# A change to a kernel

A Trainium2 kernel in Tile. Each change is traced through the code before it is run; then its result is given, and at the end why.

## The inputs

From the reference program:

~~~python
D_MODEL = 2048
BATCH = 1
SEQ = 256
DEPTH = 2
N_A_LAYERS = DEPTH // 2
N_B_LAYERS = DEPTH - N_A_LAYERS
RMS_EPS = 1e-6
E_A = D_MODEL
POOL_WINDOWS = (2, 4, 8, 16)
N_POOL_GROUPS = len(POOL_WINDOWS)
POOL_GROUP_DIM = E_A // N_POOL_GROUPS
HEAD_DIM = 128
HEADS_PER_GROUP = D_MODEL // HEAD_DIM
DILATED_PAIRS = ((128, 1), (512, 4), (2048, 16))
N_DIL_GROUPS = len(DILATED_PAIRS)
E_B = HEADS_PER_GROUP * HEAD_DIM
ROPE_THETA = 10000.0
NEG_INF = -1e30
N_A_LAYERS_2 = DEPTH // 2
N_B_LAYERS_2 = DEPTH - N_A_LAYERS_2
GM_WIDTH = 2 * D_MODEL
GM_GROUPS = 16
GM_GROUP_DIM = GM_WIDTH // GM_GROUPS
CHUNK = 128
N_HEADS = 16
QK_NOPE_DIM = 128
QK_ROPE_DIM = 64
V_HEAD_DIM = 128
Q_LORA_RANK = 512
KV_LORA_RANK = 512
ATTN_WIDTH = N_HEADS * V_HEAD_DIM
Q_BLOCK = 128
EPS = 1e-6
_drawn_inputs = setup_inputs
def setup_inputs(seed=0):
    out = dict(first_inputs(seed))
    for name, value in second_inputs(seed + 1).items():
        if name != "x":
            out[name + "_2"] = value
    return out
def setup_inputs(seed=0):
    import zlib
    import numpy as np
    out = dict(_drawn_inputs(seed))
    spreads = {}
    factors = {'norm_kv': 3.822,
     'norm_b': 3.725,
     'ada_b_2': 3.884,
     'norm_g_2': 8.0,
     'a_ln_g_2': 8.0,
     'a_ln_b_2': 8.0,
     'a_b_s_2': 3.958,
     'kv_ada_b_2': 8.0,
     'kv_norm_g_2': 8.0,
     'kv_g_kva_2': 23.758,
     'kv_g_kn_2': 24.285,
     'kv_g_kr_2': 27.996,
     'b_g_qa_2': 8.0,
     'b_g_qn_2': 26.569,
     'b_g_qr_2': 30.241}
    for name, (base, spread) in spreads.items():
        noise = np.random.default_rng([zlib.crc32(name.encode()), seed]).standard_normal(out[name].shape)
        drawn = base * np.exp(spread * noise) if base else spread * noise
        out[name] = __import__('jax').numpy.asarray(drawn.astype(out[name].dtype))
    for name, factor in factors.items():
        out[name] = (out[name] * factor).astype(out[name].dtype)
    return out
~~~

## The kernel

This version passes the check below. Parts that the changes do not touch are left out, as marked.

~~~python
import math
from contextlib import ExitStack
import numpy as np
import concourse.bass as bass
import concourse.tile as tile
from concourse import mybir
from concourse._compat import with_exitstack
F32 = mybir.dt.float32
F32R = mybir.dt.float32r
AF = mybir.ActivationFunctionType
OP = mybir.AluOpType
AX = mybir.AxisListType
PSUM = bass.MemoryType.PSUM
P = 128
D = 2048
S = 256
T = 2
NB = 512
KT = D // P
# ... lines 20 to 23 left out
CK = 2
# ... lines 25 to 40 left out
def tile_kernel(ctx: ExitStack, tc: tile.TileContext, A: dict, out: bass.AP):
    ctx.enter_context(tc.manual_schedule())
    nc = tc.nc
    act, dve, pe, pool, sp = nc.scalar, nc.vector, nc.tensor, nc.gpsimd, nc.sync
    const = ctx.enter_context(tc.tile_pool(name="const", bufs=1))
    big = ctx.enter_context(tc.tile_pool(name="big", bufs=6))
    wp = ctx.enter_context(tc.tile_pool(name="wp", bufs=5))
    t4 = ctx.enter_context(tc.tile_pool(name="t4", bufs=4))
    t2 = ctx.enter_context(tc.tile_pool(name="t2", bufs=11))
    st = ctx.enter_context(tc.tile_pool(name="st", bufs=20))
    acc_p = ctx.enter_context(tc.tile_pool(name="acc", bufs=4, space=PSUM))
    tr_p = ctx.enter_context(tc.tile_pool(name="tr", bufs=2, space=PSUM))
    scx = ExitStack()
    sc_p = scx.enter_context(tc.tile_pool(name="sc", bufs=1, space=PSUM))
# ... lines 55 to 64 left out
    def T2(name, dt=F32):
        return t2.tile([P, NB], dt, tag="t2", name=name)
# ... lines 67 to 69 left out
        return const.tile([P, 2048], F32, tag="pc", name=name)
    def acc(name):
        return acc_p.tile([P, NB], F32, tag="acc", name=name)
    def trp(name):
        return tr_p.tile([P, 4, P], F32, tag="tr", name=name)
    uid = [0]
    def nm(s):
        uid[0] += 1
        return f"{s}_{uid[0]}"
    PLAN = []
    def plan(W, n0, K=KT, nn=NB, wk0=0, first=(), k0=0):
        k, i = k0, 0
        while k < K:
            n = first[i] if i < len(first) else min(CK, K - k)
            kk = (wk0 + k) % CK
            PLAN.append((W[n0 // nn, (wk0 + k) // CK, :, kk:kk + n, :], n, nn))
            k += n
            i += 1
    def spans(cuts):
        return list(zip((0, *cuts), (*cuts, KT)))
    def plan_pair(W0, n0, W1, n1, *cuts):
        for ka, kb in spans(cuts):
            plan(W0, n0, kb, k0=ka)
            plan(W1, n1, kb, k0=ka)
    w_in_a, w_grp_a, w_out_a = A["w_in_a"], A["w_grp_a"], A["w_out_a"]
    w_in_b, w_out_b = A["w_in_b"], A["w_out_b"]
    a_w_in, a_w_out = A["a_w_in_2"], A["a_w_out_2"]
    b_w_in, w_uq, w_ukv, w_out2 = A["b_w_in_2"], A["b_w_uq_2"], A["kv_w_ukv_2"], A["b_w_out_2"]
# ... lines 98 to 108 left out
    for W in (A["w_k"], A["w_v"]):
        for hq in range(4):
# ... lines 111 to 113 left out
    for g, hq in L1:
# ... lines 115 to 120 left out
    for half in range(2):
# ... lines 122 to 125 left out
        for j in range(4):
            plan(a_w_out, j * NB, wk0=half * KT)
    plan(b_w_in, 0)
    plan(A["w_dkv"], 0)
    PLAN.append((A["w_dkr"], KT, 64))
    plan(b_w_in, NB)
    L3 = ["q0", "k0", "k1", "k2", "q1", "k3", "q2", "z1", "q3", "z2", "z3"]
    for kind, hq in L3:
        hq = int(hq)
# ... lines 135 to 145 left out
    sp.dma_start(vec, A["vecT"])
# ... lines 147 to 152 left out
    ident = const.tile([P, P], F32, name="ident")
    mhalf = const.tile([P, 16], F32, name="mhalf")
    dve.memset(mhalf, -0.5)
    def rstd(ssq, w, n, name):
        ms = ST(nm(name + "_ms"))
        dve.tensor_scalar(ms[:, :w], ssq, 1.0 / n, EPS, op0=OP.mult, op1=OP.add)
        r = ST(nm(name + "_r"))
        pool.tensor_tensor(r[:, :w], ms[:, :w], mhalf[:, :w], op=OP.pow)
# ... lines 161 to 164 left out
    def after(d, fn):
        tasks.setdefault(clk["s"] + d, []).append(fn)
    trq, headq, slow = [], [], []
    ready = set()
    def when(d, keys, fn):
        def go():
            if ready.issuperset(keys):
                fn()
            else:
                after(1, go)
        after(d, go)
    def through(d, name, fill, use):
        def go():
            pt = trp(nm(name))
            fill(pt)
            after(1, lambda: use(pt))
        if d:
            after(d, lambda: trq.append(go))
        else:
            trq.append(go)
    def after_each(d, *fns):
        for i, fn in enumerate(fns):
            after(d + i, fn)
    def fetch(c):
        src, nk, nn = PLAN[c]
        if c < NFIRST:
            xs = xk[c]
            sp.dma_start(xT[:, xs, :], A["xT"][:, xs, :])
        w = wp.tile([P, CK * NB], F32, tag="wraw", name=nm("wraw"), bufs=5)
        v = w[:, :nk * nn].rearrange("p (k n) -> p k n", k=nk)
        sp.dma_start(v, src)
        raws[c] = v
    def high(c):
        _, nk, nn = PLAN[c]
        if c < NFIRST:
            xs = xk[c]
            n = xs.stop - xs.start
            dve.tensor_mul(xT[:, xs, :], xT[:, xs, :], V("norm_a")[:, xs].unsqueeze(2).to_broadcast([P, n, 256]))
            act.activation(hH[:, xs, :], xT[:, xs, :], AF.Copy)
        wh = wp.tile([P, CK * NB], F32R, tag="wh", name=nm("wh"))
        h = wh[:, :nk * nn].rearrange("p (k n) -> p k n", k=nk)
        act.activation(h, raws[c], AF.Copy)
        parts[c] = [h]
    def low(c):
        _, nk, nn = PLAN[c]
# ... lines 210 to 212 left out
        wl = wp.tile([P, CK * NB], F32R, tag="wl", name=nm("wl"))
        l = wl[:, :nk * nn].rearrange("p (k n) -> p k n", k=nk)
        dve.tensor_sub(l, raws.pop(c), parts[c][0].bitcast(F32))
        parts[c].append(l)
    def begin():
        clk["s"] += 1
        n = len(PLAN)
        c = clk["c"]
        lows = []
        while clk["hi"] < min(n, c + clk["ahead"] + 1) and len(lows) < 2:
            high(clk["hi"])
            lows.append(clk["hi"])
            clk["hi"] += 1
        if headq and headq[0][0] <= clk["s"] and ready.issuperset(headq[0][1]) and clk["s"] >= clk["head"] + headq[0][2]:
            clk["head"] = clk["s"]
            headq.pop(0)[3]()
        for fn in tasks.pop(clk["s"], ()):
            fn()
        if trq:
            trq.pop(0)()
        for i in lows:
            low(i)
        while slow and slow[0][0] <= clk["s"]:
            slow.pop(0)[1]()
        m = 0
        while clk["dma"] < min(n, c + clk["ahead"] + 1 + FETCH) and m < 2:
            fetch(clk["dma"])
            clk["dma"] += 1
            m += 1
    def end():
        clk["due"] += clk["rate"]
        while clk["due"] >= 1:
            clk["due"] -= 1
            next(ada_gen, None)
    def take():
        c = clk["c"]
        clk["c"] += 1
        return parts.pop(c)
    def mm3(p, hH, hL, k, t, wh, wl, j, nn, start, stop):
        ts = slice(t * P, (t + 1) * P)
        pe.matmul(p[:, :nn], hH[:, k, ts], wh[:, j, :nn], start=start, stop=False)
        pe.matmul(p[:, :nn], hH[:, k, ts], wl[:, j, :nn], start=False, stop=False)
        pe.matmul(p[:, :nn], hL[:, k, ts], wh[:, j, :nn], start=False, stop=stop)
    class Stream:
        def __init__(self, names, H, L, K, order, nn=NB, lag=0):
            self.H, self.L, self.K, self.order, self.nn, self.lag = H, L, K, order, nn, lag
# ... lines 259 to 262 left out
        def step(self, i):
            n = len(self.order)
            begin()
            if i < n:
                self.ws.append(take())
            todo = [(i, j, t) for j in range(CK) for t in range(T)] if not self.lag else \
                   [(i, j, 0) for j in range(CK)] + [(i - self.lag, j, 1) for j in range(CK)]
            for ii, j, t in todo:
                if 0 <= ii < n and j < self.order[ii][2]:
                    b, k0, _ = self.order[ii]
                    if self.ps[b] is None:
                        self.ps[b] = [acc(nm(self.names[b])) for _ in range(T)]
                    mm3(self.ps[b][t], self.H, self.L, k0 + j, t, *self.ws[ii], j, self.nn,
                        k0 + j == 0, k0 + j == self.K - 1)
            end()
    def chunks(K, first=()):
        o, k = [], 0
        while k < K:
            n = first[len(o)] if len(o) < len(first) else min(CK, K - k)
            o.append((0, k, n))
            k += n
        return o
    def proj(hH, hL, K, name, nn=NB, first=()):
        s = Stream([name], hH, hL, K, chunks(K, first), nn)
# ... lines 287 to 292 stand in the diff
        s = Stream(names, H, L, KT, pair_order(*cuts))
        last = max(i for i, o in enumerate(s.order) if o[0] == 0)
        for i in range(len(s)):
            s.step(i)
            if i == last:
                done(0, s.ps[0])
        done(1, s.ps[1])
    def split_to(H, L, src):
        act.activation(H, src, AF.Copy)
        dve.tensor_sub(L, src, H.bitcast(F32))
    def transpose_block(src, name):
        pt = trp(nm(name))
        for j in range(4):
            pe.transpose(pt[:, j, :], src[:, j * P:(j + 1) * P], ident)
        return pt
    def tr_then(d, src, name, fn):
        def fill(pt):
            for j in range(4):
                pe.transpose(pt[:, j, :], src[:, j * P:(j + 1) * P], ident)
        through(d, name, fill, fn)
    def bcast_rows(ap, n):
        return bass.AP(tensor=ap.tensor, offset=ap.offset, ap=[[0, P], [1, n]])
    sc = const.tile([P, D], F32, tag="silu_c", name="silu_c")
    ada = {}
    def ada_init():
        sp.dma_start(sc, bcast_rows(A["c_2"][0], D))
        after(2, lambda: act.activation(sc, sc, AF.Silu))
    adaw = (A["ada_w0"], A["ada_w1"])
# ... lines 321 to 326 left out
    def store_row(src, dst, name, n=16):
        def cp(pt):
            row = T2(nm(name))
            dve.tensor_copy(row[:n, :P], pt[:n, 0, :])
            after(1, lambda: sp.dma_start(dst[0].rearrange("(k p) -> k p", p=P), row[:n, :P]))
        through(3, name, lambda pt: pe.transpose(pt[:n, 0, :], src, ident), cp)
    done = set()
    def ada_vec(key, W, n0):
        d = const.tile([P, 16], F32, name="ada_" + key)
        ada[key] = d
        bias = V(key + "_b")
        def part(j, half):
            clk["ada"] += 1
            if phase["name"] == "room" and clk["ada"] % 3:
                w = phase["pool"].tile([P, CK * NB], F32, tag="araw", name=nm("araw"))
            else:
                w = wp.tile([P, CK * NB], F32, tag="wraw", name=nm("araw"), bufs=5)
            sp.dma_start(w, W[n0 // P + j, half])
            def mul():
                dve.tensor_tensor_reduce(out=w, in0=w, in1=sc[:, half * 1024:(half + 1) * 1024], scale=1.0,
                                         scalar=d[:, j:j + 1] if half else bias[:, j:j + 1],
                                         op0=OP.mult, op1=OP.add, accum_out=d[:, j:j + 1])
                if (j, half) == (15, 1):
                    if key[:2] == "ga":
                        store_row(d, gates[int(key[2])], "gate_row")
                    elif key in ("sh0", "sh1"):
                        store_row(d, shd[int(key[2])], "shift_row")
                    done.add(key)
# ... lines 355 to 359 left out
    def ada_shift(i, W):
        d = ST(f"sh_dot{i}")
        def part(q, jp, row):
            clk["ada"] += 1
            w = wp.tile([P, CK * NB], F32, tag="wraw", name=nm("sraw"), bufs=5).rearrange("p (j n) -> p j n", j=2)
            sp.dma_start(w, W[q, jp])
            def mul():
                for jj in range(2):
                    a = d[:, 2 * jp + jj:2 * jp + jj + 1]
                    dve.tensor_tensor_reduce(out=w[:, jj], in0=w[:, jj], in1=row, scale=1.0, scalar=a if q else 0.0,
                                             op0=OP.mult, op1=OP.add, accum_out=a)
                if (q, jp) == (3, 1):
                    store_row(d[:, :4], shWd[i], "shW_row", 4)
                    done.add(f"shW{i}")
            slow.append((clk["s"] + 2, mul))
        for q in range(4):
            row = T2(nm("sh_row"))
            sp.dma_start(row, bcast_rows(shd[i][0, q * NB:(q + 1) * NB], NB))
# ... lines 378 to 380 left out
    def ada_all():
        for key, W, n0 in (("sh0", adaw[0], 0), ("sc0", adaw[0], D), ("ga0", adaw[0], 2 * D),
                           ("kvsh", A["kv_ada_w"], 0), ("kvsc", A["kv_ada_w"], D),
                           ("sh1", adaw[1], 0), ("sc1", adaw[1], D), ("ga1", adaw[1], 2 * D)):
            yield from ada_vec(key, W, n0)
            if key[:2] == "sc":
                yield from ada_shift(int(key[2]), A["sh_w" + key[2]])
# ... lines 388 to 392 left out
    xk = [slice(k, k + n) for _, k, n in chunks(KT, (1, 1))]
# ... lines 394 to 400 left out
    def x_load(t):
        sp.dma_start(xn[:, t, :], A["x"][0, t * P:(t + 1) * P, :])
# ... lines 403 to 406 left out
    def ssq_sum(s, name):
        r = ST(nm(name))
        dve.tensor_reduce(r[:, :T], s[:, :T * 4].rearrange("p (t j) -> p t j", t=T), axis=AX.X, op=OP.add)
        return r
    def x_inv():
        ms = ssq_sum(ssq, "ssqx")
        dve.tensor_scalar(ms[:, :T], ms[:, :T], 1.0 / D, EPS, op0=OP.mult, op1=OP.add)
        pool.tensor_tensor(inv[:, :T], ms[:, :T], mhalf[:, :T], op=OP.pow)
    def consts_0():
        sp.dma_start(ident, A["ident"])
        sp.dma_start(band, A["band"])
    after_each(6, lambda: x_load(0), consts_0, lambda: x_load(1))
    after_each(9, lambda: x_stat(0, 0), lambda: x_stat(0, 2), lambda: x_stat(1, 0), lambda: x_stat(1, 2), x_inv)
    u0 = proj(hH, hL, KT, "u0", first=(1, 1))
    yH, yL = B16(F32R, "yaH"), B16(F32R, "yaL")
    pooled = {}
    def u_evac(g, ps, d):
        us = []
        pH = t4.tile([P, 4, 256], F32R, tag="t4", name=nm("poolH"))
        pL = t4.tile([P, 4, 256], F32R, tag="t4", name=nm("poolL"))
        pooled[g] = (pH, pL)
        def copy():
            for t in range(T):
                u = T2(nm("u"))
                act.activation(u, ps[t], AF.Copy, scale=inv[:, t:t + 1])
# ... lines 432 to 434 left out
        def mix(c, pt):
            pp = two(pt)
            for cc in range(2):
                fs = slice((c + cc) * P, (c + cc + 1) * P)
# ... lines 439 to 441 left out
        for c in (0, 2):
            through(d + 2 + c // 2, "pp", lambda pt, c=c: mix(c, pt),
                    lambda pt, c=c: split_to(pH[:, c:c + 2, :], pL[:, c:c + 2, :], two(pt)))
    u_evac(0, u0, 6)
    u1 = proj(hH, hL, KT, "u1")
# ... lines 447 to 449 left out
    def gate_grp(g):
        sb = T2(nm("scale_b"))
        sp.dma_start(sb, bcast_rows(A["scale_a"][0, g * NB:(g + 1) * NB], NB))
        ps = proj(hH, hL, KT, f"ga{g}")
        sg = [T2(nm("sg")) for _ in range(T)]
        def silu():
            for t in range(T):
                act.activation(sg[t], ps[t], AF.Silu, scale=inv[:, t:t + 1])
        def scale():
            for t in range(T):
                dve.tensor_mul(sg[t], sg[t], sb)
        after_each(1, silu, scale)
        pg = proj(*pooled.pop(g), 4, f"grp{g}")
        def y():
            for t in range(T):
                dve.tensor_mul(sg[t], pg[t], sg[t])
        after(1, y)
        for t in range(T):
            ts = slice(t * P, (t + 1) * P)
            tr_then(3 + t, sg[t], "ytr", lambda pt, ts=ts: split_to(yH[:, 4 * g:4 * g + 4, ts], yL[:, 4 * g:4 * g + 4, ts], pt))
    for g in range(4):
        gate_grp(g)
        if g + 2 < 4:
# ... lines 473 to 483 stand in the diff
    kvH, kvL = B16(F32R, "kvH"), B16(F32R, "kvL")
    bH, bL = B16(F32R, "hbH"), B16(F32R, "hbL")
    ssq1 = ST("ssq_x1")
    def oa_block(j):
        js = slice(j * NB, (j + 1) * NB)
        ks = slice(4 * j, 4 * j + 4)
        xbs = [T2(nm("xb")) for _ in range(T)]
        def load():
            for t in range(T):
                sp.dma_start(xbs[t], A["x"][0, t * P:(t + 1) * P, js])
        after(4, load)
        ps = proj(yH, yL, KT, f"oa{j}")
        def add():
            for t in range(T):
                dve.tensor_add(xbs[t], ps[t], xbs[t])
        def square():
            for t in range(T):
                act.activation(ps[t], xbs[t], AF.Square, accum_out=ssq1[:, 4 * t + j:4 * t + j + 1])
        def store():
            for t in range(T):
                sp.dma_start(x1d[t * P:(t + 1) * P, js], xbs[t])
        def norms(t, pt):
            ts = slice(t * P, (t + 1) * P)
            tmps = []
            for gname, H in (("norm_kv", kvH), ("norm_b", bH)):
                tmp = T2(nm("hx")).rearrange("p (a b) -> p a b", a=4)
                dve.tensor_mul(tmp, pt, V(gname, 4 * j, 4 * j + 4).unsqueeze(2).to_broadcast([P, 4, P]))
                act.activation(H[:, ks, ts], tmp, AF.Copy)
                tmps.append(tmp)
            def lows():
                for tmp, H, L in zip(tmps, (kvH, bH), (kvL, bL)):
                    dve.tensor_sub(L[:, ks, ts], tmp, H[:, ks, ts].bitcast(F32))
            after(1, lows)
        after_each(1, add, square, store)
        for t in range(T):
            tr_then(3 + t, xbs[t], "x1tr", lambda pt, t=t: norms(t, pt))
    for j in range(4):
        oa_block(j)
# ... lines 522 to 558 stand in the diff
        def v_evac(ps=ps, hq=hq):
            for t in range(T):
                act.activation(vv[:, t, hq * NB:(hq + 1) * NB], ps[t], AF.Copy, scale=invb[0][:, t:t + 1])
        after(1, v_evac)
    clk["rate"] = 0.5
    mH, mL = B16(F32R, "mgH"), B16(F32R, "mgL")
    qTs, sgs, os_ = {}, {}, {}
    def merge(hq):
        o, sg = os_.pop(hq), sgs.pop(hq)
        for t in range(T):
            dve.tensor_mul(o[t], o[t], sg[t])
        for t in range(T):
            ts = slice(t * P, (t + 1) * P)
            tr_then(1 + t, o[t], "mgtr", lambda pt, ts=ts: split_to(mH[:, 4 * hq:4 * hq + 4, ts], mL[:, 4 * hq:4 * hq + 4, ts], pt))
    def head1(d, hq, hh):
        h = 4 * hq + hh
        hs = slice(hh * P, (hh + 1) * P)
        scale = 1.0 / math.sqrt(P)
        qT = qTs[hq]
        sm, ps = [None] * T, [None] * T
        s = []
        x = {}
        def score(t):
            nk = P * (t + 1)
            ps[t] = sc_p.tile([P, 1024], F32, tag="sc", name=nm("a1sc"))
            for g in range(3):
                pe.matmul(ps[t][:, g * nk:(g + 1) * nk], qT[g][:, hh, t * P:(t + 1) * P], kT[:, h, :nk],
                          start=True, stop=True)
        def top(t):
# ... lines 588 to 591 left out
            dve.tensor_tensor_reduce(out=sm[t][:, :n], in0=ps[t][:, :n], in1=(m0, m1)[t], scale=1.0, scalar=-3e38,
                                     op0=OP.add, op1=OP.max, accum_out=s[0][:, t:t + 1])
            dve.tensor_scalar(s[0][:, 2 + t:3 + t], s[0][:, t:t + 1], -scale, None, op0=OP.mult)
# ... lines 595 to 598 left out
        def add(t):
            nk = P * (t + 1)
            e = sm[t][:, :nk]
            for g in range(1, 3):
                dve.tensor_add(e, e, sm[t][:, g * nk:(g + 1) * nk])
            if t == 1:
                dve.reciprocal(s[0][:, 6:8], s[0][:, 4:6])
        def etr(pt):
            pe.transpose(pt[:, 0, :], sm[0][:, :P], ident)
            pe.transpose(pt[:, 1, :], sm[1][:, :P], ident)
            pe.transpose(pt[:, 2, :], sm[1][:, P:256], ident)
        def ecopy(pt):
            e = x["e"] = T2(nm("a1eT"))[:, :384].rearrange("p (i d) -> p i d", i=3)
            act.activation(e, pt[:, :3, :], AF.Copy)
            through(1, "a1po", pv, norm)
        def pv(po):
            e = x["e"]
            vs = slice(h * P, (h + 1) * P)
            pe.matmul(po[:, 0, :], e[:, 0, :], vv[:, 0, vs], start=True, stop=True)
            pe.matmul(po[:, 1, :], e[:, 1, :], vv[:, 0, vs], start=True, stop=False)
            pe.matmul(po[:, 1, :], e[:, 2, :], vv[:, 1, vs], start=False, stop=True)
        def norm(po):
            if hq in sgs:
                m = T2(nm("mh"))[:, :2 * P].rearrange("p (t d) -> p t d", t=T)
                for t in range(T):
                    dve.scalar_tensor_tensor(m[:, t, :], po[:, t, :], s[0][:, 6 + t:7 + t], sgs[hq][t][:, hs],
                                             op0=OP.mult, op1=OP.mult)
                def fill(pt):
                    for t in range(T):
                        pe.transpose(pt[:, t, :], m[:, t, :], ident)
                through(1, "mgtr", fill, lambda pt: split_to(
                    mH[:, h, :], mL[:, h, :], pt.rearrange("p a b -> p (a b)")[:, :2 * P]))
                return
            if hq not in os_:
                os_[hq] = [T2(nm("mg")) for _ in range(T)]
            for t in range(T):
                act.activation(os_[hq][t][:, hs], po[:, t, :], AF.Copy, scale=s[0][:, 6 + t:7 + t])
            if hh == 3:
                late.append(hq)
        def first():
            score(0)
            after(1, lambda: top(0))
            after(2, lambda: expo(0))
            when(2, [(("q", g, hq), 1) for g in range(3)], second)
        def second():
            score(1)
            after_each(1, lambda: top(1), lambda: (expo(1), add(0)), lambda: add(1))
            through(4, "a1et", etr, ecopy)
        headq.append((clk["s"] + d, [(("q", g, hq), 0) for g in range(3)], 4, first))
    late = []
    HEADS = {0: (5, 11, 17, 23), 1: (5, 11, 17, 23), 2: (5, 9, 13, 17), 3: (5, 9, 13, 17)}
    phase["name"] = "closing"
    for g, hq in L1:
        if (g, hq) == (1, 0):
            open_phase("score", 3)
        if g == 3:
            ps = proj(bH, bL, KT, f"gb{hq}")
            def silu(ps=ps, hq=hq):
                sgs[hq] = [T2(nm("sgb")) for _ in range(T)]
                for t in range(T):
                    act.activation(sgs[hq][t], ps[t], AF.Silu, scale=invb[0][:, t:t + 1])
                if hq in late:
# ... lines 661 to 670 stand in the diff
                clk["rate"] = (0.22, 0.22, 0.0, 0.3)[hq]
    def gmod(key, gname):
        g = ada[key]
        dve.scalar_tensor_tensor(g, ada[key], 1.0, V(gname), op0=OP.add, op1=OP.mult)
        return g
    def cols_mul(z, pt, g, j, t):
        ks = slice(4 * j, 4 * j + 4)
        dve.tensor_mul(z[:, ks, t * P:(t + 1) * P], pt, g[:, ks].unsqueeze(2).to_broadcast([P, 4, P]))
    def raw_split(z, H, L, j, t):
        ks, ts = slice(4 * j, 4 * j + 4), slice(t * P, (t + 1) * P)
        split_to(H[:, ks, ts], L[:, ks, ts], z[:, ks, ts])
    class Mod:
        def __init__(self, r, then):
            self.r, self.then = r, then
            self.rb = T2(nm("rb"))[:, :S]
            through(1, "rbc", self.fill, self.copy)
        def fill(self, pt):
            for t in range(T):
                pe.matmul(pt[:, t, :], self.r[t].to_broadcast([P, P]), ident, start=True, stop=True)
        def copy(self, pt):
            act.activation(self.rb, pt[:, :T, :].rearrange("p a b -> p (a b)"), AF.Copy)
            self.then(self)
        def split(self, z, sh, H, L, k):
            tmp = T2(nm("hx")).rearrange("p (a b) -> p a b", a=2)
            dve.tensor_mul(tmp, z[:, k:k + 2, :], self.rb.unsqueeze(1).to_broadcast([P, 2, S]))
            for i in range(2):
                act.activation(H[:, k + i, :], tmp[:, i, :], AF.Identity, bias=sh[:, k + i:k + i + 1])
            def lows():
                for i in range(2):
                    dve.scalar_tensor_tensor(L[:, k + i, :], tmp[:, i, :], sh[:, k + i:k + i + 1],
                                             H[:, k + i, :].bitcast(F32), op0=OP.add, op1=OP.subtract)
            after(1, lows)
        def all(self, d, every, z, sh, H, L):
            for i in range(8):
                if d + int(i * every):
                    after(d + int(i * every), lambda i=i: self.split(z, sh, H, L, 2 * i))
                else:
                    self.split(z, sh, H, L, 2 * i)
    def shifted(ps, r, row):
        for t in range(T):
            dve.scalar_tensor_tensor(ps[t], ps[t], r[t], row, op0=OP.mult, op1=OP.add)
    x3d = dram.tile([S, D], F32, name="x3d")
# ... lines 713 to 717 left out
    class Ob:
        def __init__(self, j, d):
            self.j, self.js = j, slice(j * NB, (j + 1) * NB)
            self.xf = {}
            after(d, self.load) if d else self.load()
        def load(self):
            self.gf = T2(nm("gf"))
            sp.dma_start(self.gf, bcast_rows(A["norm_f"][self.js], NB))
            self.xb = [T2(nm("xb")) for _ in range(T)]
            for t in range(T):
                sp.dma_start(self.xb[t], x1d[t * P:(t + 1) * P, self.js])
        def evac(self, p, t):
# ... lines 730 to 735 left out
            after(3, lambda: sp.dma_start(x3d[t * P:(t + 1) * P, self.js], xf))
        def whole(self, ps):
            def out(t, pt):
                cols_mul(z3, pt, gm0[0], self.j, t)
                raw_split(z3, rH, rL, self.j, t)
            def go():
                for t in range(T):
                    self.evac(ps[t], t)
                for t in range(T):
                    tr_then((1 if self.j == 3 else 2) + t, self.xf[t], "x3tr", lambda pt, t=t: out(t, pt))
            after(1, go)
    def stats_f():
        r = []
        for t in range(T):
            s = ST(nm("s23"))
            dve.tensor_reduce(s[:, 0:1], ssq2[t][:, :4], axis=AX.X, op=OP.add)
            dve.tensor_scalar(s[:, 2:3], s[:, 0:1], EPS / D, EPS * EPS, op0=OP.mult, op1=OP.add)
            dve.tensor_reduce(s[:, 1:2], ssq3[t][:, :4], axis=AX.X, op=OP.add)
            dve.scalar_tensor_tensor(s[:, 2:3], s[:, 1:2], 1.0 / D, s[:, 2:3], op0=OP.mult, op1=OP.add)
            r3 = ST(nm("r3"))[:, :1]
            pool.tensor_tensor(r3, s[:, 2:3], mhalf[:, 0:1], op=OP.pow)
# ... lines 757 to 770 left out
    ob.whole(proj(mH, mL, KT, "ob2"))
    ob = Ob(3, 4)
    ob.whole(proj(mH, mL, KT, "ob3"))
# ... lines 774 to 776 left out
    def gv_evac(j, ps, d=1):
        js = slice(j * NB, (j + 1) * NB)
# ... lines 779 to 786 left out
        after_each(d, gelu, bn)
    def row_load(i, to):
        need(f"shW{i}")
        row = T2(nm("shW"))
        sp.dma_start(row, bcast_rows(shWd[i][0], NB))
# ... lines 792 to 798 left out
    ps = proj(rH, rL, KT, "gv0")
    after(1, lambda: shifted(ps, mod0[0].r, row0[0]))
    gv_evac(0, ps, 2)
    after(6, lambda: clk.update(rate=0.82))
    wsT = PC("wsT")[:, :D].rearrange("p (g t) -> p g t", g=16)
    def load_ws():
        sp.dma_start(wsT, A["wsT"])
    def tri_ws():
        pool.affine_select(wsT, wsT, pattern=[[0, 16], [1, P]], compare_op=OP.is_ge, fill=0.0, base=0,
# ... lines 808 to 810 left out
    for j in range(1, 8):
        gv_evac(j, proj(hH, hL, KT, f"gv{j}"))
    ln, lnr, lnv = ST("ln"), ST("lnr"), ST("lnv")
    def ln_stats():
        for t in range(T):
            dve.bn_aggr(ln[:, 2 * t:2 * t + 2], bst[t].rearrange("p a b -> p (a b)"))
        for t in range(T):
            dve.tensor_scalar(lnv[:, t:t + 1], ln[:, 2 * t + 1:2 * t + 2], EPS, None, op0=OP.add)
        pool.tensor_tensor(lnr[:, :T], lnv[:, :T], mhalf[:, :T], op=OP.pow)
    after(3, ln_stats)
    b_s = V("b_s")
    def ln_block(j, d):
        js = slice(j * NB, (j + 1) * NB)
        lg, lb = T2(nm("lng")), T2(nm("lnb"))
        def load():
            sp.dma_start(lg, bcast_rows(A["a_ln_g_2"][0, js], NB))
            sp.dma_start(lb, bcast_rows(A["a_ln_b_2"][0, js], NB))
        def norm(t):
            v = vg[t][:, js]
            dve.tensor_scalar(v, v, ln[:, 2 * t:2 * t + 1], lnr[:, t:t + 1], op0=OP.subtract, op1=OP.mult)
            dve.tensor_mul(v, v, lg)
            dve.tensor_add(v, v, lb)
        after_each(d, load, lambda: None, lambda: norm(0), lambda: norm(1))
    def mix_block(j, ps):
        js = slice(j * NB, (j + 1) * NB)
# ... lines 836 to 841 left out
        def mix(t, pt):
            pm = pt.rearrange("p a b -> p (a b)")
            for g in range(2):
                gs = slice(g * 256, (g + 1) * 256)
                pe.matmul(pm[:, gs], wsT[:, 2 * j + g, :], vg[t][:, js][:, gs], start=True, stop=True)
        def mul(t, pt):
            v, pm = vg[t][:, js], pt.rearrange("p a b -> p (a b)")
            for g in range(2):
                gs = slice(g * 256, (g + 1) * 256)
                dve.scalar_tensor_tensor(v[:, gs], pm[:, gs], b_s[:, 2 * j + g:2 * j + g + 1], us[t][:, gs],
                                         op0=OP.add, op1=OP.mult)
        after(1, gelu)
        for t in range(T):
            through(2 + t, "mix", lambda pt, t=t: mix(t, pt), lambda pt, t=t: mul(t, pt))
    def lora_norm(ps, gname, name, pre=lambda: None):
        H = t4_more(name + "H")
        L = t4_more(name + "L")
        s = ST(nm(name + "s"))
        cs, r = [], []
        def copy():
            pre()
            for t in range(T):
                c = T2(nm(name))
                act.activation(c, ps[t], AF.Copy)
                act.activation(ps[t], ps[t], AF.Square, accum_out=s[:, t:t + 1])
                cs.append(c)
        def scale():
            for t in range(T):
                act.activation(cs[t], cs[t], AF.Copy, scale=r[0][:, t:t + 1])
        def gain(t, pt):
            ts = slice(t * P, (t + 1) * P)
            tmp = T2(nm("hx")).rearrange("p (a b) -> p a b", a=4)
            dve.tensor_mul(tmp, pt, V(gname).unsqueeze(2).to_broadcast([P, 4, P]))
            split_to(H[:, :, ts], L[:, :, ts], tmp)
        def tr():
# ... lines 877 to 945 left out
    for half in range(2):
# ... lines 947 to 957 left out
        if half == 0:
            for j in range(4):
                go = Go(0, j, 4)
# ... lines 961 to 970 left out
    for j in range(3):
        go = Go(1, j, 4)
        go.whole(proj(gH, gL, KT, f"go1{j}"))
    go = Go(1, 3, 4)
    go.whole(proj(gH, gL, KT, "go13"))
    clk["rate"] = 0.0
    for _ in ada_gen:
        assert False
    kvH, kvL = B16(F32R, "kv2H"), B16(F32R, "kv2L")
# ... lines 980 to 985 left out
        return t4.tile([P, 4, 256], dt, tag="t4", name=nm(name))
    pc = PC("pc2")
    rope2 = pc[:, 0:256].rearrange("p (t c d) -> p t c d", t=T, c=2)
# ... lines 989 to 1017 left out
    ps = proj(rH, rL, KT, "cq")
# ... lines 1019 to 1022 left out
    wh = wl = None
    for k0 in (0, KT // 2):
        begin()
        if k0 == 0:
            wh, wl = take()
# ... lines 1028 to 1032 left out
    kr = {"k": []}
# ... lines 1034 to 1069 left out
    def q_block(hq):
        qs = [phase["pool"].tile([P, 4, 192], F32, tag="t3", name=nm("q2")) for _ in range(T)]
        s = ST(nm("q2s"))
        rr, ns, as_ = [], [], []
# ... lines 1074 to 1083 left out
        for b in range(2):
            part(b, proj(qcH, qcL, 4, f"uq{hq}{b}", nn=384))
        def norm():
            dve.tensor_scalar(s[:, 8:16], s[:, 8:16], float(P // 64), None, op0=OP.mult)
            rr.append(rstd(s[:, :16], 16, P, "q2r"))
        def nope():
            for t in range(T):
                n = T2(nm("q2n"))
                dve.tensor_mul(n.rearrange("p (h d) -> p h d", h=4), qs[t][:, :, :P],
                               rr[0][:, 4 * t:4 * t + 4].unsqueeze(2).to_broadcast([P, 4, P]))
                ns.append(n)
        def ropes(t):
# ... lines 1096 to 1098 left out
            dve.tensor_mul(q4, q4, rr[0][:, 8 + 4 * t:12 + 4 * t].unsqueeze(2).to_broadcast([P, 4, 64]))
            dve.tensor_mul(a4[:, 0], q4, rt[:, 1, t, 0].unsqueeze(1).to_broadcast([P, 4, 64]))
            for o, i in ((0, 32), (32, 0)):
                dve.tensor_mul(a4[:, 1, :, o:o + 32], q4[:, :, i:i + 32],
                               rt[:, 1, t, 1, o:o + 32].unsqueeze(1).to_broadcast([P, 4, 32]))
            dve.tensor_add(a[:, :256], a[:, :256], a[:, 256:])
            as_.append(a)
        def ntr(t):
            def out(pt):
                act.activation(qs_[hq][0][:, :, t * P:(t + 1) * P], pt, AF.Copy, scale=V("g_qn"))
                ready.add(("qn", hq, t))
            tr_then(0, ns[t], "q2tr", out)
        def rtr(t):
            def fill(pr):
                for h in range(4):
                    pe.transpose(pr[:64, h, :], as_[t][:, h * 64:(h + 1) * 64], ident)
            def out(pr):
                act.activation(qs_[hq][1][:, :, t * P:(t + 1) * P], pr[:64], AF.Copy)
                ready.add(("qr", hq, t))
            through(0, "q2rt", fill, out)
        def tiles():
            qs_[hq] = (t4_more("qnT", dt=F32), t4_more("qrT", dt=F32)[:64])
        after_each(2, norm, lambda: None, nope, lambda: (ntr(0), ropes(0)), lambda: (tiles(), ntr(1), ropes(1)),
                   lambda: rtr(0), lambda: rtr(1))
    vv = big.tile([P, T, D], F32, tag="b16", name="v2")
    kT = B16(F32, "kT2")
    def ukv_pair(hq):
        kn = [T2(nm("kn")) for _ in range(T)]
        ks = ST(nm("kss"))
        def part(b, ps):
            h0 = 2 * (2 * hq + b) * P
            jks = []
            def keys():
                for t in range(T):
                    p4 = ps[t].rearrange("p (h d) -> p h d", h=4)
                    act.activation(kn[t][:, b * 256:(b + 1) * 256].rearrange("p (h d) -> p h d", h=2),
                                   p4[:, 0::2, :], AF.Copy)
                    jk = T2(nm("junk"))[:, :256].rearrange("p (h d) -> p h d", h=2)
                    act.activation(jk, p4[:, 0::2, :], AF.Square)
                    jks.append(jk)
            def vals():
                for t in range(T):
                    p4 = ps[t].rearrange("p (h d) -> p h d", h=4)
                    act.activation(vv[:, t, h0:h0 + 256].rearrange("p (h d) -> p h d", h=2), p4[:, 1::2, :], AF.Copy)
                    dve.tensor_reduce(ks[:, 4 * t + 2 * b:4 * t + 2 * b + 2], jks[t], axis=AX.X, op=OP.add)
            after_each(1, keys, vals)
        for b in range(2):
            part(b, proj(cH, cL, 4, f"ukv{hq}{b}"))
        r = []
        def norm():
            for t in range(T):
                k4 = kn[t].rearrange("p (h d) -> p h d", h=4)
                dve.tensor_mul(k4, k4, r[0][:, 4 * t:4 * t + 4].unsqueeze(2).to_broadcast([P, 4, P]))
        after(3, lambda: r.append(rstd(ks[:, :8], 8, P, "knr")))
        after(4, norm)
        for t in range(T):
            def out(pt, t=t):
                act.activation(kT[:, 4 * hq:4 * hq + 4, t * P:(t + 1) * P], pt, AF.Copy, scale=V("g_kn"))
                ready.add(("kn", hq, t))
            tr_then(6 + t, kn[t], "kntr", out)
    oH, oL = B16(F32R, "oH"), B16(F32R, "oL")
    HEADS2 = {"k0": [(10, 0, 0), (14, 0, 1)], "q1": [(2, 0, 2), (5, 0, 3), (8, 1, 0), (11, 1, 1)],
              "z1": [(1, 1, 2), (3, 1, 3), (5, 2, 0), (7, 2, 1)], "q3": [(4, 2, 2), (6, 2, 3), (8, 3, 0), (10, 3, 1), (12, 3, 2), (14, 3, 3)]}
    count = {}
    def head2(d, hq, hh):
        h = 4 * hq + hh
        hs = slice(hh * P, (hh + 1) * P)
        scale = 192.0 ** -0.5
        x = {}
        def score():
            psc = x["psc"] = sd_p.tile([P, 4, P], F32, tag="sd", name=nm("a3sc")).rearrange("p a b -> p (a b)")
            qnT, qrT = qs_[hq]
            for t in range(T):
                ts = slice(t * P, (t + 1) * P)
                o = psc[:, t * P:t * P + P * (t + 1)]
                pe.matmul(o, qnT[:, hh, ts], kT[:, h, :P * (t + 1)], start=True, stop=False)
                pe.matmul(o, qrT[:, hh, ts], krT[:, :P * (t + 1)], start=False, stop=True)
        def top():
            sm, s = x["sm"], x["s"] = T2(nm("a3sm")), ST(nm("a3s"))
            for t in range(T):
                nk = P * (t + 1)
                dve.tensor_tensor_reduce(out=sm[:, t * P:t * P + nk], in0=x["psc"][:, t * P:t * P + nk], in1=(mc0, mc1)[t],
                                         scale=1.0, scalar=-3e38, op0=OP.add, op1=OP.max, accum_out=s[:, t:t + 1])
            dve.tensor_scalar(s[:, 2:4], s[:, 0:2], -scale, None, op0=OP.mult)
# ... lines 1183 to 1187 left out
        def etr(pt):
            for i in range(3):
                pe.transpose(pt[:, i, :], x["sm"][:, i * P:(i + 1) * P], ident)
        def ecopy(pt):
            e = x["e"] = T2(nm("a3eT"))[:, :384].rearrange("p (i d) -> p i d", i=3)
            act.activation(e, pt[:, :3, :], AF.Copy)
# ... lines 1194 to 1196 left out
        def pv():
            e = x["e"]
            po = x["po"] = sd_p.tile([P, 4, P], F32, tag="sd", name=nm("a3po"))
            vs = slice(h * P, (h + 1) * P)
# ... lines 1201 to 1203 left out
        def norm():
            sz = zs[hq]
            for t in range(T):
                dve.scalar_tensor_tensor(sz[t][:, hs], x["po"][:, t, :], x["s"][:, 6 + t:7 + t], sz[t][:, hs],
                                         op0=OP.mult, op1=OP.mult)
            count[hq] = count.get(hq, 0) + 1
            if count[hq] == 4:
                for t in range(T):
                    ts = slice(t * P, (t + 1) * P)
                    tr_then(2 + t, sz[t], "otr", lambda pt, ts=ts: split_to(oH[:, 4 * hq:4 * hq + 4, ts], oL[:, 4 * hq:4 * hq + 4, ts], pt))
        def start():
            score()
            after_each(1, top, expo)
            through(3, "a3et", etr, ecopy)
        headq.append((clk["s"] + d, [(n, hq, t) for n in ("qn", "qr", "kn") for t in range(T)] + [("kr", 0)], 2, start))
    for kind, hq in L3:
        hq = int(hq)
# ... lines 1221 to 1224 left out
        else:
            z_evac(hq, proj(hH, hL, KT, f"z{hq}"))
        for hh in HEADS2.pop(kind + str(hq), ()):
            head2(*hh)
    class O2:
        def __init__(self, j, d):
            self.js = slice(j * NB, (j + 1) * NB)
            after(d, self.load)
        def load(self):
            self.gt = T2(nm("gate"))
            sp.dma_start(self.gt, bcast_rows(gates[1][0, self.js], NB))
            self.xb = [T2(nm("xb")) for _ in range(T)]
            for t in range(T):
                sp.dma_start(self.xb[t], x5d[t * P:(t + 1) * P, self.js])
        def evac(self, p, t):
# ... lines 1240 to 1242 left out
            sp.dma_start(out[0, t * P:(t + 1) * P, self.js], xb)
# ... lines 1244 to 1250 left out
    o2.whole(proj(oH, oL, KT, "o22"))
    o2 = O2(3, 4)
    clk["ahead"] = LAG
    s = Stream(["o23"], oH, oL, KT, chunks(KT), lag=LAG)
# ... lines 1255 to 1266 left out
def _constants():
    f = np.float32
    s = np.arange(S)[:, None]
    t = np.arange(S)[None, :]
    band = np.zeros((P, 4, 384), f)
    for g, w in enumerate(WINDOWS):
        m = ((s <= t) & (s > t - w)).astype(f) / np.minimum(t + 1, w).astype(f) - (s == t).astype(f)
        band[:, g, :256] = m[:P]
        band[:, g, 256:] = m[P:, P:]
    q = np.arange(S)[:, None]
    k = np.arange(S)[None, :]
    mask = np.full((S, 3, S), NEG, f)
    for g, (w, d) in enumerate(DILATED):
        mask[:, g, :][(k <= q) & (q - k <= w) & ((q - k) % d == 0)] = 0.0
    causal = np.where(k <= q, 0.0, NEG).astype(f)
    def rope(dim):
        invf = (f(1.0) / np.power(f(10000.0), np.arange(0, dim, 2, dtype=f) / f(dim))).astype(f)
        ang = (np.arange(S, dtype=f)[:, None] * invf[None, :]).astype(f)
        c, sn = np.cos(ang).astype(f), np.sin(ang).astype(f)
        tab = np.stack([np.concatenate([c, c], 1), np.concatenate([-sn, sn], 1)], 1)
        return np.ascontiguousarray(tab.reshape(T, P, 2, dim).transpose(1, 0, 2, 3))
    return {
# ... lines 1289 to 1295 stand in the diff
    ab, kb = inp["ada_b_2"], inp["kv_ada_b_2"]
    vecs = {
        "norm_a": inp["norm_a"][0], "norm_kv": inp["norm_kv"], "norm_b": inp["norm_b"][0],
        "norm_g0": inp["norm_g_2"][0], "norm_g1": inp["norm_g_2"][1], "kv_norm_g": inp["kv_norm_g_2"],
        "sh0_b": ab[0, :D], "sc0_b": ab[0, D:2 * D], "sh1_b": ab[1, :D], "sc1_b": ab[1, D:2 * D],
        "ga0_b": ab[0, 2 * D:], "ga1_b": ab[1, 2 * D:], "kvsh_b": kb[:D], "kvsc_b": kb[D:],
        "g_kva": inp["kv_g_kva_2"], "g_qa": inp["b_g_qa_2"][0],
        "g_kn": inp["kv_g_kn_2"], "g_qn": inp["b_g_qn_2"][0],
    }
    cols = [inp["a_b_s_2"][0].T if n == "b_s" else col(vecs[n]) for n, _ in _VEC]
    return {
        "vecT": np.ascontiguousarray(np.concatenate(cols, 1)),
        "xT": np.ascontiguousarray(inp["x"][0].T.reshape(KT, P, S).transpose(1, 0, 2)),
        "ada_w0": _ada_tiles(inp["ada_w_2"][0]), "ada_w1": _ada_tiles(inp["ada_w_2"][1]),
        "kv_ada_w": _ada_tiles(inp["kv_ada_w_2"]),
        "w_dkv": _tiles(inp["kv_w_dkv_2"][:, :NB]),
        "w_dkr": np.ascontiguousarray(inp["kv_w_dkv_2"][:, NB:].reshape(KT, P, 64).transpose(1, 0, 2)),
        "b_w_uq_2": _tiles(inp["b_w_uq_2"][0], 384),
        "sh_w0": _shift_tiles(inp["a_w_in_2"][0][:, 2 * D:2 * D + NB]),
        "sh_w1": _shift_tiles(inp["b_w_in_2"][0][:, :NB]),
        "wsT": np.ascontiguousarray(inp["a_w_s_2"][0].transpose(2, 0, 1)),
# ... lines 1317 to 1320 left out
def _tiles(w, nn=NB):
    k, n = w.shape
    return np.ascontiguousarray(w.reshape(k // (CK * P), CK, P, n // nn, nn).transpose(3, 0, 2, 1, 4))
def _ada_tiles(w):
    return np.ascontiguousarray(w.T.reshape(-1, P, 2, D // 2).transpose(0, 2, 1, 3))
def _shift_tiles(w):
    return np.ascontiguousarray(w.T.reshape(2, 2, P, 4, NB).transpose(3, 0, 2, 1, 4))
def build(arrays):
# ... lines 1329 to 1332 left out
    out = nc.dram_tensor("out_0", (1, S, D), F32, kind="ExternalOutput").ap()
# ... lines 1334 to 1336 left out
def arrays_of(inputs):
    inp = {k: np.asarray(v) for k, v in inputs.items()}
    arrays = {k: np.ascontiguousarray(inp[k]) for k in _DIRECT}
    for k in _WEIGHTS:
        w = inp[k][0] if k.endswith(("_a", "_b")) or k[:2] in ("a_", "b_") else inp[k]
        arrays[k] = np.concatenate([_tiles(m) for m in w]) if w.ndim == 3 else _tiles(w)
    arrays.update(_layout(inp))
    arrays.update(_constants())
# ... lines 1345 to 1351 left out
~~~

## The check

Each version is built for the chip and then run in the instruction-level simulator with its race detector on. The run must end, and the outputs must be finite and agree with the reference within bounds. A version can fail by a data race, a semaphore race, a deadlock, NaN or inf, wrong values, a read of memory that it has not written, or a refusal by the build. The simulator fills memory that was never written with NaN and refuses most reads of bytes that still belong to an earlier tile. Tile gives a tile its slot at its first write; tiles of one tag take their slots in the order in which the code first writes them, while other ready work may be reordered; a deadlock over slots is found when the kernel is built. The race detector takes semaphore waits and drains, with what follows from them, as order. Queue order serves between TensorE's matmuls and transposes, except in the row-tile case below; on another engine it does not order a compute instruction's write after an earlier compute instruction's read, whatever the distance. It also counts as data races, when nothing orders them, two engines on one PSUM bank and 32-partition quadrant, reads included; two matmuls from different row tiles of one tiling mode into one bank and quadrant; and two Pool instructions in which different Q7 cores both read or both write the same 16 partitions, the cores being counted from each operand's start partition. A wait on an engine's compute instruction covers its earlier compute instructions. Most reads of SBUF or PSUM bytes last written under another tensor's name are refused, padding included.

## Change 1, to the kernel above

~~~diff
--- before.py
+++ after.py
@@ -287,6 +287,21 @@
         for i in range(len(s)):
             s.step(i)
         return s.ps[0]
+    def proj_t(H, L, name):
+        ps = [acc(nm(name)) for _ in range(2)]
+        for k0 in range(0, KT, CK):
+            begin()
+            wh, wl = take()
+            for j in range(CK):
+                k = k0 + j
+                for n in range(4):
+                    o = ps[n // 2][:, n % 2 * S:(n % 2 + 1) * S]
+                    ns = slice(n * P, (n + 1) * P)
+                    pe.matmul(o, wh[:, j, ns], H[:, k, :], start=k == 0 and n % 2 == 0, stop=False)
+                    pe.matmul(o, wl[:, j, ns], H[:, k, :], start=False, stop=False)
+                    pe.matmul(o, wh[:, j, ns], L[:, k, :], start=False, stop=k == KT - 1)
+            end()
+        return ps
     def pair_order(*cuts):
         return [(b, k, CK) for ka, kb in spans(cuts) for b in (0, 1) for k in range(ka, kb, CK)]
     def proj2(names, H, L, cuts, done):
@@ -473,11 +488,11 @@
             u_evac(g + 2, proj(hH, hL, KT, f"u{g + 2}"), 1)
     pc = PC("pc1")
     m0, m1 = pc[:, 0:384], pc[:, 384:1152]
-    rope = pc[:, 1152:1664].rearrange("p (t c d) -> p t c d", t=T, c=2)
+    rope = pc[:, 1152:1664].rearrange("p (c t) -> p c t", c=2)
     def consts_1():
         sp.dma_start(m0, A["mask0"].rearrange("p g k -> p (g k)"))
         sp.dma_start(m1, A["mask1"].rearrange("p g k -> p (g k)"))
-        sp.dma_start(rope, A["rope1"])
+        sp.dma_start(rope, A["rope1T"])
     after(12, consts_1)
     clk["rate"] = 0.3
     x1d = dram.tile([S, D], F32, name="x1d")
@@ -522,37 +537,36 @@
     invb = []
     def inv_b():
         invb.append(rstd(ssq_sum(ssq1, "ssq1")[:, :T], T, D, "inv_b"))
-    def rope_inv():
-        for t in range(T):
-            dve.tensor_scalar(rope[:, t], rope[:, t], invb[0][:, t:t + 1], None, op0=OP.mult)
+    def inv_row(pt):
+        for t in range(T):
+            pe.matmul(pt[:, t, :], invb[0][:, t:t + 1].to_broadcast([P, P]), ident, start=True, stop=True)
+    def rope_inv(pt):
+        pb = pt[:, :T, :].rearrange("p a b -> p (a b)")
+        for c in range(2):
+            dve.tensor_mul(rope[:, c, :], rope[:, c, :], pb)
     after(4, inv_b)
-    after(6, rope_inv)
-    def rope_evac(p, t, tab, name):
-        a, b = T2(nm(name)), T2(nm(name + "b"))
-        p4 = p.rearrange("p (h d) -> p h d", h=4)
-        b4 = b.rearrange("p (h d) -> p h d", h=4)
-        dve.tensor_mul(a.rearrange("p (h d) -> p h d", h=4), p4,
-                       tab[:, t, 0].unsqueeze(1).to_broadcast([P, 4, P]))
-        for o, i in ((0, 64), (64, 0)):
-            dve.tensor_mul(b4[:, :, o:o + 64], p4[:, :, i:i + 64],
-                           tab[:, t, 1, o:o + 64].unsqueeze(1).to_broadcast([P, 4, 64]))
-        dve.tensor_add(a, a, b)
-        return a
-    def rope_block(ps, name, key, dst):
-        for t in range(T):
-            def go(t=t):
-                a = rope_evac(ps[t], t, rope, name)
-                def out(pt):
-                    act.activation(dst(t), pt, AF.Copy)
-                    ready.add((key, t))
-                tr_then(3, a, name + "tr", out)
-            after(1 + t, go)
+    through(5, "rbc", inv_row, rope_inv)
+    def rope_block(ps, key, dst):
+        cos, sin = (rope[:, c, :].unsqueeze(1).to_broadcast([P, 2, S]) for c in range(2))
+        def swap(i):
+            sw = T2(nm("sw"))
+            for o in (0, 64):
+                act.activation(sw[o:o + 64, :], ps[i][64 - o:P - o, :], AF.Copy)
+            d = dst[:, 2 * i:2 * i + 2, :]
+            dve.tensor_mul(d, ps[i].rearrange("p (h t) -> p h t", h=2), cos)
+            def add():
+                s2 = sw.rearrange("p (h t) -> p h t", h=2)
+                dve.tensor_mul(s2, s2, sin)
+                dve.tensor_add(d, d, s2)
+                if i:
+                    ready.update(((key, 0), (key, 1)))
+            after(1, add)
+        after_each(1, lambda: swap(0), lambda: swap(1))
     clk["rate"] = 0.5
     kT = B16(F32, "kT")
     vv = big.tile([P, T, D], F32, tag="b16", name="v1")
     for hq in range(4):
-        rope_block(proj(kvH, kvL, KT, f"k{hq}"), "kr", ("k", hq),
-                   lambda t, hq=hq: kT[:, 4 * hq:4 * hq + 4, t * P:(t + 1) * P])
+        rope_block(proj_t(kvH, kvL, f"k{hq}"), ("k", hq), kT[:, 4 * hq:4 * hq + 4, :])
     clk["rate"] = 0.75
     for hq in range(4):
         ps = proj(kvH, kvL, KT, f"v{hq}")
@@ -661,10 +675,10 @@
                     after(1, lambda: merge(hq))
             after(1, silu)
         else:
-            ps = proj(bH, bL, KT, f"q{g}_{hq}")
+            ps = proj_t(bH, bL, f"q{g}_{hq}")
             q = t4.tile([P, 4, 256], F32, tag="t4", name=nm("qT"))
             qTs.setdefault(hq, []).append(q)
-            rope_block(ps, "qr", ("q", g, hq), lambda t, q=q: q[:, :, t * P:(t + 1) * P])
+            rope_block(ps, ("q", g, hq), q)
             if g == 2:
                 for hh, d in enumerate(HEADS[hq]):
                     head1(d, hq, hh)
@@ -1289,7 +1303,7 @@
         "ident": np.eye(P, dtype=f), "band": band,
         "mask0": np.ascontiguousarray(mask[:P, :, :P]), "mask1": np.ascontiguousarray(mask[P:]),
         "cmask0": np.ascontiguousarray(causal[:P, :P]), "cmask1": np.ascontiguousarray(causal[P:]),
-        "rope1": rope(128), "rope2": rope(64),
+        "rope1T": np.ascontiguousarray(rope(128).transpose(3, 2, 1, 0).reshape(P, 2, S)), "rope2": rope(64),
     }
 def _layout(inp):
     col = lambda v: v.reshape(-1, P).T
~~~

### Trace

1. The hunks in order.
 - `proj_t`: two `acc` banks, stationary `wh`/`wl`, moving `H`/`L`, eight `take()` calls.
 - `rope` becomes `[P, 2, 256]` in the same columns 1152:1664, loaded from `rope1T`.
 - `inv_row`/`rope_inv`: one `tr` bank, which then scales `rope`.
 - `rope_block`: ACT copies into one `t2` tile per bank and DVE writes straight into `dst`. The `tr` transposes go.
 - The k loop and the q branch call the new forms; `q` is still a `t4` tile.
 - The table key becomes `rope1T`.

2. `proj_t`, k=0: n=0 writes bank 0 columns 0:256 with `start` true, and n=1 writes 256:512 with `start` false. Does n=1 add to stale data? The Trainium skill's PSUM page says a first matmul clears the bits of the whole 2 KiB bank, and a clear bit makes the next matmul overwrite. Queue order puts n=0 first; n=2 and n=3 repeat this in bank 1. A middle trip, k=7, only adds. At k=15, `stop=k == KT - 1` ends each half. Eight trips of two k match the eight chunks of `proj`.

3. Shapes: `wh[:, j, ns]` is [128,128], `H[:, k, :]` is [128,256], so `o` is [head dim, token]. For `ps[i]`, columns `(h t)` hold heads 2i and 2i+1, matching `dst[:, 2 * i:2 * i + 2, :]`.

4. Table: `rope(128)` is (P, T, 2, 128). `transpose(3, 2, 1, 0)` gives (128, 2, T, P), and the reshape puts token t*128+p on the last axis. For o=0, `sw[0:64]` takes partitions 64:128, and for o=64 it takes 0:64; the table carries -sin in its first half. The value equals the removed formula. Every start partition is 0 or 64, and each DVE op has at most one PSUM input.

5. `inv_row` forms out[m,n] = sum over k of inv[k]*ident[k,n] = inv[n]. `inv_b` runs at +4, the fill at +5 or after any queued transposes, and `rope_inv` one step later. The first `swap` is at +9, so the scaling is emitted first with about two steps to spare. The second `start=True` clears bits only, and the data of t=0 stays.

6. ACT and DVE both read `ps[i]` in `swap`. Is that a bank conflict? Both reads belong to one tile, and the tile framework serializes any same-bank pair of two engines within a tensor, so the pair is ordered. The two `acc` tiles are released after `swap`, well before a third pair is written.

7. `t2`: one `sw` per bank replaces `a` and `b` per token block, and no tile waits for a transpose. Pressure falls.

8. `t4`: has the moment of the first write to `q` moved? With the projection ended at step s, the old first write was `act.activation(dst(t), pt, AF.Copy)`: `go` at s+1, transpose at s+4, copy at s+5. The new one is `dve.tensor_mul(d, ...)` in `swap(0)` at s+1. It is four steps earlier and now sits on DVE.

9. The pool has `bufs=4`. Three `q` tiles of group hq live until the last head's `score(1)`, and the first `q` of hq+1 takes the fourth slot. The second `q` of hq+1 therefore needs the first slot back. The release point is the last head's `second`, two steps after its start.

10. Head times, with step 0 the end of the q2 projection. Previously `ready` for t=0 was set at about step 5, after the `headq` test of that step, so the heads started at 6, 11, 17, 23 for hq 0 and 1, and at 6, 10, 14, 18 for hq 2. Now they start at 5, 11, 17, 23 and 5, 9, 13, 17. The last `score(1)` is at 25 in the first case and moves from 20 to 19 in the second.

11. Group hq 0 or 1, with one `gb` projection among the next three: the second `q` projection ends at 24, and its `swap(0)` is at 25. `second` was put in `tasks[25]` at step 23 and `swap(0)` at the end of step 24, so the score is emitted first and the slot comes free. Without that `gb`, the old copy at 21 would have preceded the read at 25 and hung the passing version, so a `gb` stands there.

12. Group hq 2: the list `L1` is left out. What do the printed lines imply? `HEADS[2]` is packed at the minimum spacing of 4, where hq 0 and 1 use 6. The `late` path exists for a gate computed after its group's heads. A gate `silu` at 17 or 25 would fall among the old norms at about 15 to 27 and split the group between `os_` and `sgs`, so a late gate comes at 33 or later. These fit (0,3) and (1,3) following (2,2) directly, with the projection of (1,3) ending at 16. The old copy then fell at 22, behind one queued head transpose and two steps after the read at 20. This placement is inferred, not printed.

13. That case now: at step 17 `headq` emits the last head's `score(0)`, then `swap(0)` of (1,3) puts its `tensor_mul` on DVE. It needs the slot of hq 2's first `q`, whose last reader is `score(1)` at step 19. `score(1)` needs the single `sc` slot (`bufs=1`), released by `top(0)`, a DVE instruction emitted at step 18 behind the blocked multiply. DVE is strict FIFO and `manual_schedule()` is set. DVE thus waits for PE, and PE waits for a later DVE instruction: a cycle.

14. The other new waits: `ready.update` comes after both adds are emitted, so the heads read finished `q` data. `kT` is complete long before the first head.

15. Weighing: arithmetic, PSUM bits and bank order close. The one thing that does not is the `t4` first write moved four steps earlier. If `L1` puts two q projections straight after (2,2), the build should find a slot deadlock. If a `gb` stands between, step 11's order lets it through. The packed `HEADS[2]` and the `late` path favour the former, so a deadlock is the forecast, with the unseen list as the doubt.

Verdict before the run: it deadlocks (chance of passing: 38 in 100).

### Result

The version deadlocked.

~~~text
DeadlockException: Deadlock detected!
Tile wraw_1280_8032 (needed by I-8033, InstDMACopy from kernel.py::195) is waiting for a slot of tag 'wraw' of pool 'wp' (bufs=5); all of that tag's slots are held by wraw_1250_7824, wraw_1255_7863, wraw_1260_7898, wraw_1269_7946, wraw_1275_7991.
Tile qT_1261_7924 (needed by I-7939, InstTensorTensor from kernel.py::556) is waiting for a slot of tag 't4' of pool 't4' (bufs=4); all of that tag's slots are held by qT_1094_6714, qT_1140_7029, qT_1180_7328, qT_1215_7605.
Tile a1sc_1277_8020 (needed by I-8021, InstMatmult from kernel.py::599) is waiting for a slot of tag 'sc' of pool 'sc' (bufs=1); all of that tag's slots are held by a1sc_1265_7929.
If the tiles on a line above must be live at the same time, raise bufs= for their tag or give some of them another tag.
  line 1363, in kernel: nc = build(arrays)
  line 1348, in build: with tile.TileContext(nc) as tc:
~~~

## Trying a fix

Steps 9, 12 and 13 found this fault. `qT_1261` is the second query tile of group 3. Its `InstTensorTensor` I-7939 needs the slot of `qT_1094`, whose last reader `score(1)`, I-8021 on `a1sc_1277`, waits for `top(0)` to free `a1sc_1265`. The `wraw` line follows from that. The repair puts this write after `score(1)`.

~~~diff
--- before.py
+++ after.py
@@ -547,5 +547,5 @@
     after(4, inv_b)
     through(5, "rbc", inv_row, rope_inv)
-    def rope_block(ps, key, dst):
+    def rope_block(ps, key, dst, d0=1):
         cos, sin = (rope[:, c, :].unsqueeze(1).to_broadcast([P, 2, S]) for c in range(2))
         def swap(i):
@@ -562,5 +562,5 @@
                     ready.update(((key, 0), (key, 1)))
             after(1, add)
-        after_each(1, lambda: swap(0), lambda: swap(1))
+        after_each(d0, lambda: swap(0), lambda: swap(1))
     clk["rate"] = 0.5
     kT = B16(F32, "kT")
@@ -679,5 +679,5 @@
             q = t4.tile([P, 4, 256], F32, tag="t4", name=nm("qT"))
             qTs.setdefault(hq, []).append(q)
-            rope_block(ps, ("q", g, hq), q)
+            rope_block(ps, ("q", g, hq), q, 4 if (g, hq) == (1, 3) else 1)
             if g == 2:
                 for hh, d in enumerate(HEADS[hq]):
~~~

The projection of (1,3) ends at step 16, so its multiply moves from 17 to 20, behind `top(0)` at 18 and `score(1)` at 19. Its banks are read until 22; the next projection uses the other `acc` pair and a third pair starts at 25. The two `sw` tiles now meet one `a1eT`, which the eleven `t2` slots should hold. The unseen `L1` and a later hidden slot fault remain as risks. Chance of passing: 77 in 100.

The patched version stopped with an error in the simulator.

~~~text
RuntimeError: I-2833: start=False matmul into k0_487_2547 outside an open accumulation group in that PSUM bank (none started, already stopped, or the data belongs to another group): missing start=True?
~~~

### A second try, on top of the first

The first fault is gone: the version now builds. The simulator shows a second fault that the deadlock hid. I-2833 is a `start=False` matmul into `k0_487_2547`, a bank of the first `proj_t`. Each bank has one `start=True`, at k=0 of its even `n`, and the odd `n` joined that open group without complaint. But `stop=k == KT - 1` is set for both halves. At k=15 the even half's last matmul closes the bank's group, and the odd half still has three `start=False` matmuls to issue. Some 286 numbers after the tile's 2547, against 24 matmuls per trip plus the loads and splits, fits the eighth trip. Step 2 took the two stops as harmless. Each bank needs a single stop, on its last matmul, where `n` is odd. A second start would clear the first half's bits.

~~~diff
--- before.py
+++ after.py
@@ -300,5 +300,5 @@
                     pe.matmul(o, wh[:, j, ns], H[:, k, :], start=k == 0 and n % 2 == 0, stop=False)
                     pe.matmul(o, wl[:, j, ns], H[:, k, :], start=False, stop=False)
-                    pe.matmul(o, wh[:, j, ns], L[:, k, :], start=False, stop=k == KT - 1)
+                    pe.matmul(o, wh[:, j, ns], L[:, k, :], start=False, stop=k == KT - 1 and n % 2 == 1)
             end()
         return ps
~~~

With n=1 and n=3 carrying the stops at k=15, each bank holds one group, from one start through 96 matmuls to one stop, and both halves are read only afterwards. The other printed groups start and stop each region by themselves. The flag adds no instruction, so the build stays as it was. What remains is a value, written-bit or race fault in the rotated evacuation, which this stop came before, or in the `rbc` scaling. Chance of passing: 84 in 100.

The patched version passed the check.

Both faults are gone for the check; nothing ran on a chip. The late write cures the cycle by moving the evacuation of (1,3) three steps later. Its step numbers rest on a guess at `L1`, which is left out. The `stop` edit makes the flag match the bank's group; the Trainium skill's PSUM page says that setting this flag has no observable effect on the chip. So the second edit only quiets the check: it changes nothing that a chip would compute. "Its banks are read until 22" is false: `swap(1)` reads last at 21, and the add at 22 reads no PSUM bank. The first edit did not pass alone; the second was not run alone.

## Why change 1 failed

Two rules decide. Slots are given at first write under a fixed order; this comes from the code and the message. Before the change, in the placement that step 12 infers, the ACT copy fell at step 22, two steps after the slot's last reader at 20, so nothing that this reader needed was queued behind the copy.

For outputs on all 128 partitions, as here, the simulator keeps one accumulation group per PSUM bank: a stop closes it for every column. `proj` was safe because each of its banks holds a single output with its own stop.

On a chip. The build stops while the instructions are being ordered, so no program exists and nothing reaches a chip.

The trace in hindsight. Step 13 decided the deadlock, with the slot count of step 9 and the four-step move of step 8; these hold. Steps 11 and 12 placed the `gb` projections without the left-out list `L1`, and step 12 said so ("inferred, not printed"). The runs support that placement: the delay given to (1,3) alone let the build finish. They do not print the list.

Step 2 erred at k=15, where it let `stop` end "each half". It had counted one start per bank, and the same count was due for the stop. Step 15 then called the PSUM bits closed. The patched version keeps the `start` flags, the bank reads and the table layout of steps 2 to 6.

To carry over. When a change moves the first write of a pooled tile earlier or to another engine under a manual schedule, find the last reader of the slot it reuses. Check that nothing this reader needs, such as the release of a single-buffer PSUM slot, is queued behind the new write on its engine. Where two outputs on all 128 partitions share a PSUM bank under one start, give the bank one stop as well, on its last matmul.
